# A change to a kernel

A Trainium2 kernel in raw Bass. Each change is traced through the code before it is run; then its result is given, and at the end why.

## The inputs

From the reference program:

~~~python
D_MODEL = 1024
BATCH = 1
SEQ = 512
DEPTH = 1
GRID_W = 64
CTX_LEN = 256
NORM_EPS = 1e-6
N_MOD = 6
NA_HEADS = 16
NA_HEAD_DIM = 64
NA_WIDTH = NA_HEADS * NA_HEAD_DIM
NA_KH = 8
NA_KW = 16
ROPE_BASE = 10000.0
SSD_WIDTH = 2 * D_MODEL
SSD_HEAD_DIM = 64
SSD_HEADS = SSD_WIDTH // SSD_HEAD_DIM
SSD_GROUPS = 4
SSD_STATE = 128
SSD_CONV = 5
SSD_CHUNK = 128
SSD_XBC = SSD_WIDTH + 2 * SSD_GROUPS * SSD_STATE
N_EXPERTS = 16
EXPERT_FF = 2048
EC_CAPACITY_FACTOR = 2
IN_COLS = 3 * NA_WIDTH + SSD_WIDTH + SSD_XBC + 2 * SSD_HEADS + 2 * D_MODEL
DEPTH_2 = 2
HEAD_DIM = 64
N_HEADS = D_MODEL // HEAD_DIM
N_HEADS_A = N_HEADS // 4
N_HEADS_B = N_HEADS // 4
N_HEADS_C = N_HEADS - N_HEADS_A - N_HEADS_B
WIDTH_A = N_HEADS_A * HEAD_DIM
WIDTH_B = N_HEADS_B * HEAD_DIM
WIDTH_C = N_HEADS_C * HEAD_DIM
DIFF_DIM = HEAD_DIM // 2
ROPE_THETA = 500000.0
ROPE_FRACTION = 4
Q_BLOCK = 128
MOBA_BLOCK = 256
MOBA_TOPK = 3
MOBA_Q_CHUNK = 32
SW_BLOCK = 128
CONV_WIDTH = 3
EPS = 1e-6
def setup_inputs(seed=0):
    out = dict(first_inputs(seed))
    for name, value in second_inputs(seed + 1).items():
        if name != "x":
            out[name + "_2"] = value
    return out
def setup_inputs(seed=0):
    import zlib
    import numpy as np
    out = dict(_drawn_inputs(seed))
    spreads = {}
    factors = {'norm_post_ffn': 7.358,
     'na_rpb': 8.0,
     'ssd_d_skip': 3.347,
     'g_mix_2': 3.477,
     'lambda_k1_2': 4.677,
     'lambda_q2_2': 3.232,
     'lambda_k2_2': 3.15,
     'g_diff_2': 5.768,
     'g_ffn_2': 3.087,
     'conv_b_2': 5.911,
     'g_final_2': 2.839}
    for name, (base, spread) in spreads.items():
        noise = np.random.default_rng([zlib.crc32(name.encode()), seed]).standard_normal(out[name].shape)
        drawn = base * np.exp(spread * noise) if base else spread * noise
        out[name] = jnp.asarray(drawn.astype(out[name].dtype))
    for name, factor in factors.items():
        out[name] = (out[name] * factor).astype(out[name].dtype)
    return out
~~~

## The kernel

This version passes the check below. Parts that the changes do not touch are left out, as marked.

~~~python
import itertools
import math
import numpy as np
import concourse.bass as bass
from concourse import mybir
from contextlib import ExitStack
F32 = mybir.dt.float32
I32 = mybir.dt.int32
ALU = mybir.AluOpType
ACT = mybir.ActivationFunctionType
AX = mybir.AxisListType
EPS = 1e-6
NEG = -1e30
MAGIC = 12582912.0
WSLOT = 2048
# ... lines 16 to 18 left out
    parts, at, n = [], {}, 0
# ... lines 20 to 22 left out
        at[name] = (n, n + a.shape[1])
# ... lines 24 to 26 left out
        at[group] = (sum(b - a for g, (a, b) in at.items() if len(g) == 1), n)
# ... lines 28 to 64 left out
        self.at, self.count, self.final = {}, {}, False
    def restart(self):
        self.count, self.final = {}, True
    def up(self, sem, *keys, by=1):
        v = self.count.get(id(sem), 0) + by
        self.count[id(sem)] = v
        for k in keys:
            assert self.at.setdefault(k, (sem, v)) == (sem, v), k
        return sem, by
    def now(self, sem, back=0):
        return sem, max(self.count.get(id(sem), 1) - back, 1)
# ... lines 76 to 87 left out
class Pool:
# ... lines 89 to 92 left out
        self.n, self.taken, self.user, self.held = 0, {}, {}, set()
    def take(self, key, among=None):
        free = [k for k in among or range(len(self.bufs)) if k not in self.held]
        k = min(free, key=lambda k: self.taken.get(k, k - 100))
        self.n += 1
        before, self.taken[k], self.user[k], self.place[key] = self.user.get(k), self.n, key, k
        return self.bufs[k], before
    def hold(self, *keys):
        self.held.update(self.place[key] for key in keys)
    def let(self, *keys):
        for key in keys:
            self.n += 1
            self.taken[self.place[key]] = self.n
            self.held.discard(self.place[key])
    def of(self, key):
        return self.bufs[self.place.get(key, 0)]
# ... lines 109 to 139 left out
def build(nc, A, out):
    ctx = ExitStack()
    with ctx:
# ... lines 143 to 145 left out
        def S(name):
            if name not in sems:
                sems[name] = ctx.enter_context(nc.semaphore(name))
            return sems[name]
        M = Marks()
        up, at, now, mark = M.up, M.get, M.now, M.mark
        def sb(a, n):
            return arena[:, a:a + n]
        def r3(ap, n):
            return ap.rearrange("p (a b) -> p a b", b=n)
# ... lines 156 to 179 left out
        NW = 5
        WR = place(NW * WSLOT)
# ... lines 182 to 187 left out
        BASE = top[0]
# ... lines 189 to 193 left out
        PS = Pool([psum[:, 512 * i:512 * i + 512] for i in range(8)])
        PALL, PA, PG = list(range(8)), [3, 4, 5, 6, 7], [0, 1, 2]
# ... lines 196 to 200 left out
        W = ring([WR[:, i * WSLOT:(i + 1) * WSLOT] for i in range(NW)])
        slots = list(range(NW))
        def sp_block(sp, key, nk, n, src):
            buf, before = W.take(key, slots)
            if before:
                sp.wait_ge(*at("wfree", before))
            sp.dma_start(r3(buf[:, 0:nk * n], n), src).then_inc(*up(S(f"w_in{W.place[key]}"), ("wfull", key), by=16))
        def sp_cols(sp, nm, src, rows, c0, n, r0=0):
# ... lines 209 to 213 left out
        def wt(nm, kt, n):
            step = WSLOT // n
            return W.of((nm, kt // step))[:, (kt % step) * n:(kt % step + 1) * n]
        def open_bank(pe, key, pool):
            bank, before = PS.take(key, pool)
            if before:
                pe.wait_ge(*at("free", before))
            return bank
        def shaped(bank, l, r):
            return bank[0:math.prod(l.shape[1:]), 0:math.prod(r.shape[1:])]
        def pe_gemm(pe, nm, nkt, n, outs, stat, mov, pool, done):
            step = WSLOT // n
            for idx, i in enumerate(outs):
                b = open_bank(pe, (nm, i), pool)
                for kt in range(nkt):
                    if idx == 0 and kt % step == 0:
                        pe.wait_ge(*at("wfull", (nm, kt // step)))
# ... lines 231 to 306 left out
        def act_tile_sums(act, nm, X, i, junk, halves=(0, 1)):
# ... lines 308 to 319 left out
        def act_tile_rows(act, nm, X, i, xn):
            act.wait_ge(*at("rx", nm, i))
            act.activation(xn[:, i, 512:1024], X[:, i, 512:1024], ACT.Copy, bias=0.0, scale=rx[:, i:i + 1]).then_inc(*up(S("act_xn"), ("xn", nm, i, 1)))
        def pe_tile_turn(pe, nm, i, xn, pools):
            for h in range(2):
                key = (nm, "T", i, h)
                b = open_bank(pe, key, pools[h])
                pe.wait_ge(*at("xn", nm, i, h))
                for c in range(4):
                    t = pe.transpose(b[:, c * 128:(c + 1) * 128], xn[:, i, h * 512 + c * 128:h * 512 + (c + 1) * 128], ident)
                t.then_inc(*up(S("pe_turn"), ("full", key)))
# ... lines 331 to 358 left out
        HT = r3(sb(BASE, 6144), 768)
        PB = BASE + 6144
# ... lines 361 to 385 left out
        def pe_ada_product(pe, chunk, half):
            a = ("ada", chunk, half)
            b = open_bank(pe, a, PALL)
            for kt in range(8):
                if kt % 4 == 0:
                    pe.wait_ge(*at("wfull", (a, kt // 4)))
                g = kt % 4
                mm = pe.matmul(b[32 * g:32 * g + 32, :], cv3[:, kt, :], wt(a, kt, 512), start=kt < 4, stop=kt > 3)
                if kt % 4 == 3:
                    mm.then_inc(*up(S("pe_ada"), ("wfree", (a, kt // 4)), ("full", a) if kt == 7 else ("half", a)))
# ... lines 396 to 405 left out
        def dve_ada_cols(dve, chunk, half, gain=None):
# ... lines 407 to 441 left out
        def turned_x(e, turned, j):
            e.wait_ge(*at("full", ("HT", "x", j)))
            turned(e, "x", j, j, PS.of(("HT", "x", j)), HT[:, j, 0:512], True)
        def turned_c(e, turned, jp):
            e.wait_ge(*at("full", ("HT", "c", jp)))
# ... lines 447 to 469 left out
        def act_scaled(act, nm, i, src, dst):
            act.activation(dst, src, ACT.Copy, bias=0.0, scale=ssq_of[nm][0][:, i:i + 1]).then_inc(*up(S("act_xn"), ("xn", nm, i)))
# ... lines 472 to 657 left out
        def pe_conv(pe, nm, i, pool):
            parts = ((1, 0, 512),) if nm == "CF" else ((1, 0, 512), (2, 512, 768))
            for part, a, z in parts:
                b = open_bank(pe, (nm, i, part), pool)
                for kt in range(8):
                    if i == 0 and part == 1 and kt % 4 == 0:
                        pe.wait_ge(*at("wfull", (nm, kt // 4)))
                    if nm == "BF" and i == 0:
                        pe.wait_ge(*at("HT", *(("x", kt) if part == 1 else ("c", kt // 2))))
# ... lines 667 to 671 left out
        def act_pad(act, nm, i):
# ... lines 673 to 675 left out
            act.activation(pad[:, 2:514], PS.of((nm, i, 1))[:, 0:512], ACT.Copy, bias=0.0, scale=1.0).then_inc(
# ... lines 677 to 680 left out
            act.activation(pad[:, 518:774], PS.of((nm, i, 2))[:, 0:256], ACT.Copy, bias=0.0, scale=1.0).then_inc(
# ... lines 682 to 749 left out
        def pe_dt(pe):
            pe.wait_ge(*at("wfull", ("dt", 0)))
            w = r3(W.of(("dt", 0))[:, 0:512], 64)
            for n, (a, z) in enumerate(((0, 512), (512, 768))):
# ... lines 754 to 757 left out
                mm.then_inc(*up(S("pe_dt"), ("full", ("dtT", n)), *([("wfree", ("dt", 0))] if n else [])))
# ... lines 759 to 797 left out
        def dve_dt(dve):
# ... lines 799 to 814 left out
            dve.tensor_tensor(acs, acs, atot, ALU.subtract).then_inc(*up(v))
# ... lines 816 to 829 left out
            dve.tensor_copy(ac3[:, :, 32:64], r3(b[:, 192:384], 32)).then_inc(*up(v, ("free", "ac"), ("ac",)))
# ... lines 831 to 833 left out
            dve.tensor_tensor(wst, atot, acs, ALU.subtract).then_inc(*up(v, ("wsa",)))
            dve.tensor_scalar(lnd, dt[:, 0:256], 1e-37, None, ALU.max).then_inc(*up(v, ("dtmin",)))
            dve.tensor_tensor(early, con("uge"), ident, ALU.subtract).then_inc(*up(v))
# ... lines 837 to 843 left out
            dve.tensor_tensor(acs[:, 0:256], lnd, acs[:, 0:256], ALU.subtract).then_inc(*up(v, ("aclog",)))
# ... lines 845 to 870 left out
        def act_turn_x(act, g, i):
# ... lines 872 to 876 left out
            act.activation(xs2[g % 2][:, 4:6, i * 128:(i + 1) * 128], r3(PS.of(key)[:, 0:256], 128), ACT.Copy, bias=0.0, scale=1.0).then_inc(
# ... lines 878 to 1087 left out
        def act_finish(act, g, part):
            for i in (2 * part, 2 * part + 1):
# ... lines 1090 to 1093 left out
                act.activation(yTb[t % 2], PS.of(key), ACT.Copy, bias=0.0, scale=gssd[:, t:t + 1]).then_inc(*up(S("act_fin"), ("free", key)))
# ... lines 1095 to 1249 left out
        def pe_att_2(pe, J, pool):
# ... lines 1251 to 1266 left out
            def values(i, u):
# ... lines 1268 to 1283 left out
                mm.then_inc(*up(S("pe_value"), ("full", ("o2", J.id, p))))
# ... lines 1285 to 1290 left out
            def let(i, u):
                if u.last and u.two:
                    PS.let(("o2", J.id, u.pair))
            yield from att2_steps(J, (5, let), (2, turn), (3, values), (4, means), (0, scores))
        def act_att_2(act, J):
# ... lines 1296 to 1300 left out
            def turned(i, u):
                for c, h in u.turns:
                    if h == 1:
# ... lines 1304 to 1307 left out
                        act.activation(J.turned(u, h), blocks(PS.of(key)[:, 0:u.nk]), ACT.Copy, bias=0.0, scale=1.0).then_inc(
                            *up(S("act_pt"), ("free", key), ("PT2", J.id, i, c)))
            def outs(i, u):
                p = u.pair
                if u.last and u.two:
                    act.wait_ge(*at("full", ("o2", J.id, p)))
                    if p:
                        act.wait_ge(*at("full", ("hm", J.id, p - 1)))
                    act.activation(hsq, PS.of(("o2", J.id, p)), ACT.Square, bias=0.0, scale=0.125).then_inc(*up(S("act_heads"), ("hsq", J.id, p)))
                elif u.last and p % 2:
                    act.wait_ge(*at("full", ("o2", J.id, p)))
# ... lines 1319 to 1321 left out
                    for n, (d, b) in enumerate(pieces):
                        keys = [("free", ("o2", J.id, p)), ("oT2", J.id, p)] if n == len(pieces) - 1 else []
                        act.activation(d, b, ACT.Copy, bias=0.0, scale=1.0).then_inc(*up(S("act_oT"), *keys))
# ... lines 1325 to 1334 left out
        def dve_att_2(dve, J):
# ... lines 1336 to 1371 left out
            def outs(i, u):
                p = u.pair
                if u.last and not u.two and p % 2 == 0:
                    dve.wait_ge(*at("full", ("o2", J.id, p)))
# ... lines 1376 to 1381 left out
            def heads(i, u):
# ... lines 1383 to 1395 left out
                dve.scalar_tensor_tensor(out=oT2[:, p, :], in0=PS.of(("o2", J.id, p)), scalar=J.gain, in1=hy, op0=ALU.mult, op1=ALU.mult).then_inc(
# ... lines 1397 to 1404 left out
        def pe_rope_proj(pe, nm, i, src, key, pool):
            b = open_bank(pe, (key, "raw"), pool)
            if i == 0:
                pe.wait_ge(*at("wfull", (nm, 0)))
# ... lines 1409 to 1411 left out
        def act_rope(act, key, tmp, prev, scale):
# ... lines 1413 to 1415 left out
            act.activation(tmp[0], PS.of((key, "raw")), ACT.Copy, bias=0.0, scale=scale).then_inc(*up(S("act_raw"), ("free", (key, "raw")), ("raw", key)))
# ... lines 1417 to 1419 left out
        def dve_rope(dve, key, tmp, sin, half, dests, before=()):
# ... lines 1421 to 1465 left out
        nacos, nasin, near, edge = con("nacos"), con("nasin"), con("near"), con("edge")
# ... lines 1467 to 1473 left out
        class Near:
# ... lines 1475 to 1497 left out
            def values(self, u):
                V = nv2[u.n // 2]
                left = lambda j: lambda h: V[:, j, 64 * (4 * (u.n % 2) + 2 * u.r + h):64 * (4 * (u.n % 2) + 2 * u.r + h) + 64]
# ... lines 1501 to 1544 left out
        def pool_near_mid(pool, p):
            for c in range(2):
                if p:
                    pool.wait_ge(*at("max2", "na", 4 * p - 1, c))
                for e in range(2):
                    keys = [("near_tab", p, c, 1)] if e else []
                    pool.tensor_tensor(r3(ntab[c][1][:, 128 * e:128 * e + 128], 16), r3(braw[c], 32)[:, :, 16 * e:16 * e + 16],
                                       rep(near[:, 16 * e:16 * e + 16], 8), ALU.add).then_inc(*up(S("pool_near"), *keys))
# ... lines 1553 to 1559 left out
        def pe_na_qk(pe, n, pool):
            for r in range(4):
                nm, i = ("qk"[r // 2], n), r % 2
                mm = pe_rope_proj(pe, nm, i, HT, ("na", n, r), pool)
                mm.then_inc(*up(S("pe_qk"), ("full", (("na", n, r), "raw")), *([("wfree", (nm, 0))] if r == 1 else [])))
                if r > 1:
# ... lines 1566 to 1568 left out
                    mm.then_inc(*up(S("pe_qk"), ("full", ("kc", n, i)), *([("wfree", (nm, 0))] if r == 3 else [])))
                yield
        def act_by_blocks(act):
            act.wait_ge(*at("gone", 3, "pe"))
            for kt in range(1, 8, 2):
                act.activation(HTn[:, kt, :].rearrange("p (g r c) -> p g r c", g=4, r=8), HT[:, kt, 0:512].rearrange("p (r g c) -> p g r c", g=4, r=8),
                               ACT.Copy, bias=0.0, scale=1.0).then_inc(*up(S("act_htn"), ("HTn", kt)))
        def dve_by_blocks(dve):
            dve.wait_ge(*at("gone", 3, "pe"))
            for kt in range(0, 8, 2):
                dve.tensor_copy(HTn[:, kt, :].rearrange("p (g r c) -> p g r c", g=4, r=8), HT[:, kt, 0:512].rearrange("p (r g c) -> p g r c", g=4, r=8)).then_inc(
# ... lines 1580 to 1598 left out
        def act_na_qk(act, n):
            if n == 0:
                wait_all(act, SET0)
            for r in range(4):
                act_rope(act, ("na", n, r), ntmp[r % 2], na_prev(n, r), 0.125 if r < 2 else 1.0)
                if r > 1:
                    act.wait_ge(*at("full", ("kc", n, r - 2)))
                    wait_all(act, keys_read(n))
                    act.activation(sb(nk2[n % 2] + 896 * (r - 2) + 640, 256), PS.of(("kc", n, r - 2))[:, 0:256], ACT.Copy, bias=0.0, scale=1.0).then_inc(
                        *up(S("act_raw"), ("free", ("kc", n, r - 2)), ("kcs", n, r - 2)))
                yield
        def act_na_v(act, m):
            if m == 0:
                act.wait_ge(*at("gone", 3, "pool"))
            for i in range(6):
                if i % 2:
                    key = (("v", m), i)
                    act.wait_ge(*at("full", key))
                    act.activation(nv2[m][:, i, :], PS.of(key), ACT.Copy, bias=0.0, scale=1.0).then_inc(*up(S("act_v"), ("free", key), ("V", m, i)))
# ... lines 1618 to 1626 left out
        def dve_na_qk(dve, n, after=None):
# ... lines 1628 to 1684 left out
        def act_branch_ssd(act):
            for half in range(2):
                for n, _ in enumerate(act_gates(act, "s", half)):
                    if half == 0 and n == 2:
                        wait_all(act, [*ROWS_END, ("full", ("s2", "na", last_unit(NEAR.units, 2), 1)), ("roped", ("na", 3, 3)), ("full", ("o2", "na", 3))])
# ... lines 1690 to 1740 left out
        X = r3(sb(BASE, 4096), 1024)
        HTm = r3(sb(SB + 11264, 4096), 512)
        HT2 = r3(sb(PB, 4096), 512)
# ... lines 1744 to 1876 left out
        def dve_lambdas(dve):
# ... lines 1878 to 1885 left out
            dve.tensor_tensor(lamv[:, 8:10], lamv[:, 6:8], lamv[:, 4:6], ALU.subtract).then_inc(*up(v))
# ... lines 1887 to 1903 left out
        def pe_logits(pe, i, pools):
# ... lines 1905 to 1908 left out
            for h in range(2):
                pe.wait_ge(*at("HT", "r1", i, h))
# ... lines 1911 to 1943 left out
        def act_router(act):
            act.wait_ge(*at("logmax"))
            act.activation(aff, aff, ACT.Exp, bias=0.0, scale=1.0).then_inc(*up(S("act_router"), ("affe",)))
            for i in range(4):
                for hf_ in range(2):
                    act.wait_ge(*at("full", ("h2", i, hf_)))
                    act.activation(h2[:, i, hf_ * 512:hf_ * 512 + 512], PS.of(("h2", i, hf_)), ACT.Copy, bias=0.0, scale=1.0).then_inc(
                        *up(S("act_h2"), ("free", ("h2", i, hf_)), ("h2", i, hf_)))
        def dve_router(dve):
# ... lines 1953 to 1957 left out
            dve.tensor_tensor(r3(aff, 16), b, bc(sv16[:, 0:4], 16), ALU.subtract).then_inc(*up(v, ("free", "logits"), ("logmax",)))
# ... lines 1959 to 1965 left out
            for n in range(8):
                left = wrk[0:16, :] if n else PS.of("affT")[0:16, :]
                if n:
                    dve.wait_ge(*now(v))
                dve.max(m8[0:16, :], left).then_inc(*up(v))
                dve.wait_ge(*now(v))
                dve.match_replace(wrk[0:16, :], m8[0:16, :], left, -1.0).then_inc(*up(v, *([("taken",)] if n == 7 else [] if n else [("free", "affT")])))
# ... lines 1973 to 2017 left out
        def act_gather(act, m):
            key = ("xg", m, 1)
            act.wait_ge(*at("full", key))
            act.activation(xgb[:, 4:8, :], r3(PS.of(key), 128), ACT.Copy, bias=0.0, scale=1.0).then_inc(*up(S("act_xg"), ("free", key), ("xgs", m, 1)))
# ... lines 2022 to 2024 left out
            act.activation(PTm[m % 2], PS.of(("PT", m)), ACT.Copy, bias=0.0, scale=1.0).then_inc(*up(S("act_PT"), ("free", ("PT", m)), ("PTm", m)))
# ... lines 2026 to 2078 left out
        def act_X_back(act):
            for key in ((("e", 0, 1, "g", 0), 0), (("e", 0, 1, "g", 1), 0), (("d", 7, 0), 7)):
                act.wait_ge(*at("wfull" if key[0][0] == "d" else "wfree", key))
# ... lines 2082 to 2101 left out
        def sp_last_halves(sp):
            bufs = []
            for j in range(2):
                buf, before = W.take((("d", 7, j), 7), slots)
                sp.wait_ge(*at("wfree", before))
                bufs.append(r3(buf, 1024))
            for n in range(2):
                for j in range(2):
                    src = A["w_exp_down"][14 + j][1792:2048, HALF[n]].rearrange("(p k) n -> p k n", k=2)
                    if n:
                        sp.dma_start(bufs[j][:, :, HALF[1]], src).then_inc(*up(S(f"w_in{W.place[(('d', 7, j), 7)]}"), ("wfull", (("d", 7, j), 7)), by=16))
                    else:
                        sp.dma_start(bufs[j][:, :, HALF[0]], src).then_inc(*up(S("vec_in0" if j else "consts_in"), ("first_half", j), by=16))
        def pe_pair(pe, names, nkb, lhs, key):
            banks = [open_bank(pe, (key, n), PALL) for n in range(2)]
            for kb in range(nkb):
# ... lines 2118 to 2120 left out
                for j in range(2):
                    pe.wait_ge(*at("wfull", (names[j], kb)))
# ... lines 2123 to 2134 left out
        def pe_last_products(pe, banks, lhs):
            for n in range(2):
                for j in range(2):
                    pe.wait_ge(*(at("wfull", (("d", 7, j), 7)) if n else at("first_half", j)))
# ... lines 2139 to 2177 left out
        def act_experts(act, m):
# ... lines 2179 to 2192 left out
            for n in range(1 if m == 7 else 2):
                key = (("yo", m), n)
                act.wait_ge(*at("full", key))
                act.activation(yob[:, n * 512:n * 512 + 512], PS.of(key), ACT.Copy, bias=0.0, scale=1.0).then_inc(
# ... lines 2197 to 2299 left out
        pads3, padrows = [sb(o + 516 * i, 514) for i in range(4)], r3(sb(o, 2064), 516); o += 2064
        accs3 = [sb(o + 512 * i, 512) for i in range(4)]; o += 2048
        xnb = r3(sb(o - 4112, 4096), 1024)
        QT = [r3(sb(o + 2048 * i, 2048), 128) for i in range(2)]
        QS = [r3(sb(o + 4096 + 1024 * i, 1024), 256) for i in range(3)]
# ... lines 2305 to 2327 left out
        def pe_qk_2(pe, L, n, pool):
            for r in range(4):
                nm, i = (("q2", "k2")[r // 2], L, n), r % 2
                mm = pe_rope_proj(pe, nm, i, HT2, rope2(L, n, r), pool)
                mm.then_inc(*up(S("pe_qk"), ("full", (rope2(L, n, r), "raw")), *([("wfree", (nm, 0))] if i else [])))
                yield
        V_ORDER = (0, 2, 1, 3)
        def pe_v_2(pe, L, n, pool, order=range(4)):
# ... lines 2336 to 2343 left out
        def act_v_2(act, L, n, i):
            if i % 2:
                key = (("v2", L, n), i)
                act.wait_ge(*at("full", key))
                if n > 1:
                    act.wait_ge(*at("full", ("o2", L, 2 * n - 3)))
                act.activation(sets2[n % 2][2][:, i, :], PS.of(key)[:, 0:256], ACT.Copy, bias=0.0, scale=1.0).then_inc(
                    *up(S("act_v"), ("free", key), ("V2", L, n, i)))
        def dve_v_2(dve, L, n, i):
            if i % 2 == 0:
                key = (("v2", L, n), i)
                dve.wait_ge(*at("full", key))
                if n > 1:
                    dve.wait_ge(*at("full", ("o2", L, 2 * n - 3)))
# ... lines 2358 to 2387 left out
        def pe_first_2(pe, L, nm, v, tiles):
            for i in tiles:
                for h in range(2):
                    pe.wait_ge(*at("HT", nm, i, h))
# ... lines 2392 to 2395 left out
        def pe_first_of_0(pe):
            v = pe_v_2(pe, 0, 0, PALL)
            for i in range(4):
                pe_tile_turn(pe, "r2", i, h2, (PALL, PALL))
# ... lines 2400 to 2410 left out
        class Causal:
# ... lines 2412 to 2431 left out
            def turned_before(self, u):
                return [("full", ("o2", self.id, u.pair - 2))] if u.pair > 1 else []
            def values_ready(self, u):
                return [("V2", self.id, u.n, j) for j in (2, 3)]
            def values(self, u):
                V = sets2[u.n % 2][2]
# ... lines 2438 to 2449 left out
        def sp_out_2(sp, L, kt0, nk):
            for half in range(2):
                sp_cols(sp, ("wo", L, kt0, half), A["w_out_2"][L], 128 * nk, 512 * half, 512, r0=kt0)
                yield from idle(4)
        def pe_out_2(pe, L, pool):
            for j in (4, 5):
                pe.wait_ge(*at("oT2", L, j))
            for half in range(2):
                yield from pe_gemm(pe, ("wo", L, 0, half), 6, 512, range(4), lambda i, kt, w: oT2[:, kt, i * 128:(i + 1) * 128],
                                   lambda i, kt, w: w, pool, "pe_out2")
        def dve_out_2(dve, L):
            for half in range(2):
                for i in range(4):
                    key, d = (("wo", L, 0, half), i), X[:, i, HALF[half]]
# ... lines 2464 to 2466 left out
        def pe_last_out_2(pe, L):
            for j in (6, 7):
                pe.wait_ge(*at("oT2", L, j))
            for i in range(4):
                for half in range(2):
                    nm = ("wo", L, 6, half)
                    b = open_bank(pe, (nm, i), PALL)
                    if i == 0:
                        pe.wait_ge(*at("wfull", (nm, 0)))
                    for kt in range(2):
                        mm = pe.matmul(b, oT2[:, 6 + kt, i * 128:(i + 1) * 128], wt(nm, kt, 512), start=kt == 0, stop=kt == 1)
                    mm.then_inc(*up(S("pe_out2"), ("full", (nm, i)), *([("wfree", (nm, 0))] if i == 3 else [])))
                if i > 1:
                    pe_tile_turn(pe, ("f", L), i - 2, xnb, (PALL, PALL))
            mark(("attn_end", L), S("pe_out2"))
        def act_last_out_2(act, L):
            nm = ("f", L)
            for i in range(6):
                if i > 1:
                    act_tile_cols(act, nm, i - 2, 1, HT2, mlp_scale(L), None)
                if i < 4:
                    act_tile_sums(act, nm, X, i, junk3)
                if 0 < i < 5:
                    act_tile_rows(act, nm, X, i - 1, xnb)
        def dve_last_out_2(dve, L):
            nm = ("f", L)
            for i in range(6):
                if i < 4:
                    for half in range(2):
                        key, d = (("wo", L, 6, half), i), X[:, i, HALF[half]]
                        dve.wait_ge(*at("full", key))
                        dve.wait_ge(*at("Xo", L, half, i))
                        dve.tensor_tensor(d, PS.of(key), d, ALU.add).then_inc(*up(S("dve_X"), ("free", key), ("X", nm, i, half)))
                if i > 1:
                    dve_tile_cols(dve, nm, i - 2, 0, HT2, mlp_scale(L), None)
                if 0 < i < 5:
                    dve_tile_rows(dve, nm, X, i - 1, xnb)
        UPS = [(s, i) for s in range(11) for i in range(4)]
        def sp_mlp(sp, L):
            Wu = A["w_up_2"][L]
            for s in range(11):
                for kg in range(2):
                    key = (("up", L, s), kg)
                    buf, before = W.take(key, slots)
                    if before:
                        sp.wait_ge(*at("wfree", before))
                    for v in range(2):
                        sp.dma_start(r3(buf, 512)[:, :, 256 * v:256 * v + 256],
                                     Wu[kg * 512:kg * 512 + 512, 2816 * v + 256 * s:2816 * v + 256 * s + 256].rearrange("(k p) n -> p k n", p=128)).then_inc(
                            *up(S(f"w_in{W.place[key]}"), ("wfull", key) if v else ("whalf", key), by=16))
            Wd = A["w_down_2"][L].rearrange("(h q p) n -> p q h n", h=2, q=11)
            for d in range(2):
                for q in range(11):
# ... lines 2520 to 2526 stand in the diff
        DSTEPS += [(k, q) for q in range(4, 8) for k in DORDER] + [(k, q) for k in DORDER for q in range(8, 11)]
        def d_block(L, d, q, h, half):
            return r3(W.of((("dn", L, d), q)), 1024)[:, h, HALF[half]]
        def d_act(d, kt, far):
            i = d + 2 * far
            return actT[:, kt, 128 * i:128 * i + 128]
        def d_sum(d, q, t):
            return DT[(11 * d + q) % 4][:, 512 * t:512 * t + 512]
        def d_act_sum(d, q, t):
            return DS[(11 * d + q) % 4][:, 128 * t:128 * t + 128]
        def pe_down_product(pe, L, d, k, q):
            act_ = {1: d_act(d, q, 0), 2: d_act(d, q + 11, 0), 3: d_act_sum(d, q, 2), 4: d_act(d, q + 11, 1),
                    5: d_act_sum(d, q, 0), 6: d_act_sum(d, q, 1), 7: d_act(d, q, 1)}[k]
            if k in (4, 5, 6):
                w = d_sum(d, q, {5: 0, 6: 1, 4: 2}[k])
            else:
                w = d_block(L, d, q, int(k in (2, 3)), int(k in (3, 7)))
            b = open_bank(pe, ("dp", L, d, k), PALL) if q == 0 else PS.of(("dp", L, d, k))
            if k == 1:
                pe.wait_ge(*at("wfull", (("dn", L, d), q)))
                pe.wait_ge(*at("act", L, q))
            elif k == 2:
                pe.wait_ge(*at("act", L, q + 11))
            elif k == 6:
                pe.wait_ge(*at("DS", L, d, q))
            mm = pe.matmul(b, act_, w, start=q == 0, stop=q == 10)
            keys = [("full", ("dp", L, d, k))] if q == 10 else []
            if k == 7:
                keys += [("wfree", (("dn", L, d), q)), ("dused", L, 11 * d + q)]
            if keys:
                mm.then_inc(*up(S("pe_down"), *keys))
        def pe_down(pe, L, d, between=lambda q: None):
            for k, q in DSTEPS:
# ... lines 2560 to 2566 stand in the diff
            return 4 * s + 2 * v + b
        def q_weight(L, p, k, kt):
            s, v = QUADS[p]
            if k in QSUM:
                return QT[p % 2][:, 4 * QSUM[k] + kt, :]
            c = 256 * v + (128 if k == 3 else 0)
            return wt(("up", L, s), kt if k == 1 else 4 + kt, 512)[:, c:c + 128]
        def q_tokens(k, kt):
            return {1: HT2[:, kt, 0:256], 2: HT2[:, 4 + kt, 0:256], 3: QS[2][:, kt, :], 4: HT2[:, 4 + kt, 256:512],
                    5: QS[0][:, kt, :], 6: QS[1][:, kt, :], 7: HT2[:, kt, 256:512]}[k]
        def pe_up_product(pe, L, p, k, b, *keys):
            for kt in range(4):
                mm = pe.matmul(b, q_weight(L, p, k, kt), q_tokens(k, kt), start=kt == 0, stop=kt == 3)
            if keys:
                mm.then_inc(*up(S("pe_up"), *keys))
        def pe_up_quad(pe, L, p):
            s, v = QUADS[p]
            left, right = slice(0, 256), slice(256, 512)
            b = open_bank(pe, ("u1", L, p), PALL)
            pe.wait_ge(*at("wfull", (("up", L, s), 0)))
            pe_up_product(pe, L, p, 1, b[:, left], ("full", ("u1", L, p)))
            b = open_bank(pe, ("u26", L, p), PALL)
# ... lines 2589 to 2643 stand in the diff
                    act_gate(act, L, b - 3)
                    act_gate(act, L, b - 2)
        def act_down_copy(act, L, d):
            key = ("dp", L, d, 1)
            act.wait_ge(*at("full", key))
            if d:
                act.wait_ge(*at("dout", L, 0))
            act.activation(ht, PS.of(key), ACT.Copy, bias=0.0, scale=1.0).then_inc(*up(S("act_pad"), ("free", key), ("d1", L, d)))
        def act_gate(act, L, n):
            s, i = UPS[n]
            ti = ti_of(s, i)
            act.wait_ge(*at("padread", L, n))
            act.activation(accs3[n % 4], accs3[n % 4], ACT.Silu, bias=vcb[:, 24 + L * 44 + ti:24 + L * 44 + ti + 1], scale=1.0).then_inc(
                *up(S("act_gate2"), ("gate2", L, n)))
# ... lines 2658 to 2671 stand in the diff
                s0, i0 = UPS[n - 4]
                pool.wait_ge(*at("act", L, 2 * s0 + i0 % 2))
            pool.tensor_scalar(accs3[n % 4], pads3[n % 4][:, 0:512], w3(L, 0, ti_of(s, i)), None, ALU.mult).then_inc(*up(S("pool_acc"), ("acc3", L, n)))
        def dve_mlp(dve, L):
            v = S("dve_quad")
            for i in (2, 3):
                dve.wait_ge(*at("HT", ("f", L), i, 0))
                dve.wait_ge(*at("HT", ("f", L), i, 1))
            for k in range(4):
# ... lines 2681 to 2712 stand in the diff
            key = ("u26", L, p)
            dve.wait_ge(*at("s1", L, p))
            dve.wait_ge(*at("full", key))
            dve.tensor_tensor(q_pads(p, 2, 258), r3(PS.of(key), 256), rep(pads3[q_unit(p, 1) % 4][:, 2:258], 2), ALU.add).then_inc(
                *up(S("dve_quad"), ("free", key), ("c11", L, p)))
        def dve_quad_late(dve, L, p):
            v, pad = S("dve_quad"), pads3[q_unit(p, 1) % 4]
            near, far = pad[:, 2:258], pad[:, 258:514]
            four, seven = ("u45", L, p), ("u73", L, p)
            dve.wait_ge(*at("c11", L, p))
            dve.wait_ge(*at("full", seven))
            dve.tensor_tensor(far, PS.of(seven)[:, 0:256], near, ALU.add).then_inc(*up(v, ("c2", L, p)))
            dve.wait_ge(*at("full", four))
            dve.tensor_tensor(near, PS.of(four)[:, 256:512], near, ALU.add).then_inc(*up(v, ("c1", L, p)))
            dve.wait_ge(*at("c2", L, p))
            dve.tensor_tensor(q_pads(p, 258, 514), r3(PS.of(four), 256), rep(far, 2), ALU.add).then_inc(*up(v, ("free", four)))
            dve.wait_ge(*at("c1", L, p))
            dve.tensor_tensor(near, PS.of(seven)[:, 256:512], near, ALU.add).then_inc(*up(v, ("free", seven), ("c22", L, p)))
        def dve_quad_sum(dve, L, p, k):
            s, v = QUADS[p]
            nm, q, d = ("up", L, s), QT[p % 2], S("dve_quad")
            left = [r3(W.of((nm, h)), 512)[:, :, 256 * v:256 * v + 128] for h in range(2)]
            right = [r3(W.of((nm, h)), 512)[:, :, 256 * v + 128:256 * v + 256] for h in range(2)]
            q1, q2, q3, q4 = (q[:, 4 * t:4 * t + 4, :] for t in range(4))
            if k == 5:
                for h in range(2):
                    dve.wait_ge(*at("wfull", (nm, h)))
                if p > 1:
                    dve.wait_ge(*at("full", ("u73", L, p - 2)))
                dve.tensor_tensor(q1, right[0], left[0], ALU.subtract).then_inc(*up(d, ("Q", L, p, 5)))
            elif k == 7:
                dve.tensor_tensor(q3, right[1], right[0], ALU.subtract).then_inc(*up(d, ("Q", L, p, 7)))
            elif k == 6:
                dve.wait_ge(*at("Q", L, p, 5))
                dve.tensor_tensor(q2, right[1], q1, ALU.subtract).then_inc(*up(d, ("Q", L, p, 6)))
            else:
                dve.wait_ge(*at("Q", L, p, 6))
                dve.tensor_tensor(q4, left[1], q2, ALU.subtract).then_inc(*up(d, ("Q", L, p, 4)))
        def dve_taps(dve, L, n):
            s, i = UPS[n]
            ti, ac, pad = ti_of(s, i), accs3[n % 4], pads3[n % 4]
            dve.wait_ge(*at("acc3", L, n))
            dve.scalar_tensor_tensor(out=ac, in0=pad[:, 1:513], scalar=w3(L, 1, ti), in1=ac, op0=ALU.mult, op1=ALU.add).then_inc(*up(S("dve_acc")))
            dve.wait_ge(*now(S("dve_acc")))
            dve.scalar_tensor_tensor(out=ac, in0=pad[:, 2:514], scalar=w3(L, 2, ti), in1=ac, op0=ALU.mult, op1=ALU.add).then_inc(
                *up(S("dve_acc"), ("padread", L, n)))
            if i > 1:
                dve.wait_ge(*at("gate2", L, n - 2))
                dve.wait_ge(*now(S("dve_acc")))
                dve.scalar_tensor_tensor(out=actT[:, 2 * s + i - 2, :], in0=ac, scalar=vcb[:, 24 + L * 44 + ti:24 + L * 44 + ti + 1],
                                         in1=accs3[(n - 2) % 4], op0=ALU.add, op1=ALU.mult).then_inc(*up(S("dve_act"), ("act", L, 2 * s + i - 2)))
        def dve_down_sums(dve, L, d, q):
# ... lines 2765 to 2768 left out
            a11, a12, a21, a22 = (d_act(d, q + 11 * h, far) for far in range(2) for h in range(2))
            dve.wait_ge(*at("wfull", (("dn", L, d), q)))
            if g > 3:
                dve.wait_ge(*at("dused", L, g - 4))
            elif g:
                dve.wait_ge(*at("full", ("u73", L, len(QUADS) - 1)))
            else:
                dve.wait_ge(*at("full", ("u73", L, len(QUADS) - 2)))
            dve.wait_ge(*at("act", L, q + 11))
            dve.tensor_tensor(t1, b12, b11, ALU.subtract).then_inc(*up(v))
            dve.tensor_tensor(s1, a21, a22, ALU.add).then_inc(*up(v, ("DS1", L, d, q)))
            dve.tensor_tensor(b12, b22, b12, ALU.subtract).then_inc(*up(v))
            dve.wait_ge(*at("DS1", L, d, q))
            dve.tensor_tensor(t2, b22, t1, ALU.subtract).then_inc(*up(v, ("DT2", L, d, q)))
            dve.tensor_tensor(s2, s1, a11, ALU.subtract).then_inc(*up(v, ("DS2", L, d, q)))
            dve.tensor_tensor(a21, a11, a21, ALU.subtract).then_inc(*up(v))
            dve.wait_ge(*at("DT2", L, d, q))
            dve.tensor_tensor(t4, b21, t2, ALU.subtract).then_inc(*up(v))
            dve.wait_ge(*at("DS2", L, d, q))
            dve.tensor_tensor(s4, a12, s2, ALU.subtract).then_inc(*up(v, ("DS", L, d, q)))
        def dve_down_out(dve, L, d, nm):
            v, near, far = S("dve_X"), X[:, d, :], X[:, d + 2, :]
            p1, p2, p3, p4, p5, p6, p7 = (("dp", L, d, k) for k in range(1, 8))
            dve.wait_ge(*at("d1", L, d))
            dve.tensor_tensor(near[:, 0:512], ht, near[:, 0:512], ALU.add).then_inc(*up(v))
            dve.wait_ge(*at("full", p2))
            dve.wait_ge(*now(v))
            dve.tensor_tensor(near[:, 0:512], PS.of(p2), near[:, 0:512], ALU.add).then_inc(*up(v, ("free", p2), ("X", nm, d, 0)))
            dve.wait_ge(*at("full", p6))
            dve.tensor_tensor(ht, PS.of(p6), ht, ALU.add).then_inc(*up(v, ("free", p6), ("d16", L, d)))
            dve.wait_ge(*at("full", p5))
            dve.tensor_tensor(near[:, 512:1024], PS.of(p5), near[:, 512:1024], ALU.add).then_inc(*up(v, ("dn1", L, d)))
            dve.tensor_tensor(far[:, 512:1024], PS.of(p5), far[:, 512:1024], ALU.add).then_inc(*up(v, ("free", p5), ("df1", L, d)))
            dve.wait_ge(*at("dn1", L, d))
            dve.tensor_tensor(near[:, 512:1024], ht, near[:, 512:1024], ALU.add).then_inc(*up(v, ("dn2", L, d)))
            dve.tensor_tensor(far[:, 0:512], ht, far[:, 0:512], ALU.add).then_inc(*up(v, ("df0", L, d)))
            dve.wait_ge(*at("full", p3))
            dve.wait_ge(*at("dn2", L, d))
            dve.tensor_tensor(near[:, 512:1024], PS.of(p3), near[:, 512:1024], ALU.add).then_inc(*up(v, ("free", p3), ("X", nm, d, 1)))
            dve.wait_ge(*at("df1", L, d))
            dve.tensor_tensor(far[:, 512:1024], ht, far[:, 512:1024], ALU.add).then_inc(*up(v, ("dout", L, d)))
            dve.wait_ge(*at("full", p4))
            dve.wait_ge(*at("df0", L, d))
            dve.tensor_tensor(far[:, 0:512], PS.of(p4), far[:, 0:512], ALU.add).then_inc(*up(v, ("free", p4), ("df2", L, d)))
            dve.wait_ge(*at("full", p7))
            dve.wait_ge(*at("df2", L, d))
            dve.tensor_tensor(far[:, 0:512], PS.of(p7), far[:, 0:512], ALU.add).then_inc(*up(v, ("X", nm, d + 2, 0)))
            dve.wait_ge(*at("dout", L, d))
            dve.tensor_tensor(far[:, 512:1024], PS.of(p7), far[:, 512:1024], ALU.add).then_inc(*up(v, ("free", p7), ("X", nm, d + 2, 1)))
# ... lines 2818 to 2824 left out
        def pe_between(pe):
            nm, v = ("a", 1), pe_v_2(pe, 1, 0, PALL, V_ORDER)
            def turned(q):
                if q in (4, 5):
                    pe_tile_turn(pe, nm, 2 * q - 8, xnb, ([spare_bank()], [spare_bank()]))
# ... lines 2830 to 2834 left out
            for i in (1, 3):
                pe_tile_turn(pe, nm, i, xnb, (PALL, PALL))
                pe_first_2(pe, 1, nm, v, (i,))
        def act_between(act):
# ... lines 2839 to 2841 left out
            for i in (0, 2):
                act_tile_sums(act, nm, X, i, junk3)
                act_tile_rows(act, nm, X, i, xnb)
            for i in (0, 2):
                act_tile_cols(act, nm, i, 1, HT2, attn_scale(1), None)
            act_down_copy(act, 0, 1)
            for i in (1, 3):
                act_tile_sums(act, nm, X, i, junk3)
                act_tile_rows(act, nm, X, i, xnb)
            act_tile_cols(act, nm, 1, 1, HT2, attn_scale(1), None)
            act_tile_cols(act, nm, 3, 1, HT2, attn_scale(1), None)
# ... lines 2853 to 2855 left out
        def dve_between(dve):
            nm = ("a", 1)
            dve_down_first(dve, 0, nm)
            for i in (0, 2):
                dve_tile_rows(dve, nm, X, i, xnb)
            for q in range(4, 7):
                dve_down_sums(dve, 0, 1, q)
            dve_tile_cols(dve, nm, 0, 0, HT2, attn_scale(1), None)
            dve_down_sums(dve, 0, 1, 7)
            dve_tile_cols(dve, nm, 2, 0, HT2, attn_scale(1), None)
# ... lines 2866 to 2932 left out
        def pe_program(pe):
            pe_start(pe)
            weave(pe_bc(pe), pe_ada_rest(pe), 1)
            banks = PALL[:]
# ... lines 2937 to 3068 left out
    consts, at = shape_constants()
# ... lines 3070 to 3080 left out
~~~

## The check

Each version is built for the chip and then run in the instruction-level simulator with its race detector on. The run must end, and the outputs must be finite and agree with the reference within bounds. A version can fail by a data race, a semaphore race, a deadlock, NaN or inf, wrong values, a read of memory that it has not written, or a refusal by the build. The simulator fills memory that was never written with NaN and refuses most reads of bytes that still belong to an earlier tile. The race detector takes semaphore waits and drains, with what follows from them, as order. Queue order serves between TensorE's matmuls and transposes, except in the row-tile case below; on another engine it does not order a compute instruction's write after an earlier compute instruction's read, whatever the distance. It also counts as data races, when nothing orders them, two engines on one PSUM bank and 32-partition quadrant, reads included; two matmuls from different row tiles of one tiling mode into one bank and quadrant; and two Pool instructions in which different Q7 cores both read or both write the same 16 partitions, the cores being counted from each operand's start partition. A wait on an engine's compute instruction covers its earlier compute instructions. Most reads of SBUF or PSUM bytes last written under another tensor's name are refused, padding included.

## Change 1, to the kernel above

~~~diff
--- before.py
+++ after.py
@@ -2520,7 +2520,7 @@
                     sp_block(sp, (("dn", L, d), q), 2, 1024, Wd[:, q])
         def pe_mlp(pe, L):
             pe_up_first(pe, L)
-            for p in range(len(QUADS)):
+            for p in range(2, len(QUADS)):
                 pe_up_quad(pe, L, p)
         DORDER = (1, 2, 6, 5, 3, 4, 7)
         DSTEPS = [(k, q) for q in range(4) for k in (1, 2)] + [(k, q) for q in range(4) for k in DORDER[2:]]
@@ -2560,7 +2560,7 @@
                 pe_down_product(pe, L, d, k, q)
                 if k == 7:
                     between(q)
-        QUADS = [(s, v) for s in range(1, 11) for v in range(2)]
+        QUADS = [(s, v) for s in range(11) for v in range(2)]
         QSUM = {5: 0, 6: 1, 7: 2, 4: 3}
         def q_unit(p, b):
             s, v = QUADS[p]
@@ -2589,55 +2589,62 @@
             pe.wait_ge(*at("wfull", (("up", L, s), 1)))
             pe_up_product(pe, L, p, 2, b[:, left])
             pe.wait_ge(*at("Q", L, p, 6))
-            if p == 0:
-                pe.wait_ge(*at("QS", L, 2))
             pe_up_product(pe, L, p, 6, b[:, right], ("full", ("u26", L, p)))
             b = open_bank(pe, ("u45", L, p), PALL)
             pe.wait_ge(*at("Q", L, p, 4))
             pe_up_product(pe, L, p, 4, b[:, left])
             pe_up_product(pe, L, p, 5, b[:, right], ("full", ("u45", L, p)))
             b = open_bank(pe, ("u73", L, p), PALL)
-            if p == 0:
-                pe.wait_ge(*at("QS", L, 3))
             pe_up_product(pe, L, p, 7, b[:, left])
             pe_up_product(pe, L, p, 3, b[:, right], ("full", ("u73", L, p)), *([("wfree", (("up", L, s), h)) for h in range(2)] if v else []))
         def pe_up_first(pe, L):
-            nm = ("up", L, 0)
-            banks = [open_bank(pe, (nm, i), PALL) for i in range(4)]
-            for t in range(2):
-                for i in range(4):
-                    if t == 0 and 0 < i < 3:
-                        pe_tile_turn(pe, ("f", L), i + 1, xnb, (PALL, PALL))
-                    for kt in range(8):
-                        if i == 0 and kt % 4 == 0:
-                            if t == 0:
-                                pe.wait_ge(*at("wfull", (nm, kt // 4)))
-                            for x in (2 * t, 2 * t + 1):
-                                pe.wait_ge(*at("HT", ("f", L), x, kt // 4))
-                        mm = pe.matmul(banks[i][:, 256 * t:256 * t + 256], wt(nm, kt, 512)[:, i * 128:(i + 1) * 128], HT2[:, kt, 256 * t:256 * t + 256],
-                                       start=kt == 0, stop=kt == 7)
-                        keys = [("wfree", (nm, kt // 4))] if t and i == 3 and kt % 4 == 3 else []
-                        if t and kt == 7:
-                            keys.append(("full", (nm, i)))
-                        if keys:
-                            mm.then_inc(*up(S("pe_up"), *keys))
+            b = {}
+            left, right = slice(0, 256), slice(256, 512)
+            for p in range(2):
+                for nm in ("u1", "u26"):
+                    b[nm, p] = open_bank(pe, (nm, L, p), PALL)
+            for h in range(2):
+                pe.wait_ge(*at("wfull", (("up", L, 0), h)))
+                for x in range(2):
+                    pe.wait_ge(*at("HT", ("f", L), x, h))
+            for p in range(2):
+                pe_up_product(pe, L, p, 1, b["u1", p][:, left], ("full", ("u1", L, p)))
+                pe_up_product(pe, L, p, 2, b["u26", p][:, left])
+                pe_tile_turn(pe, ("f", L), p + 2, xnb, (PALL, PALL))
+            for p in range(2):
+                b["u45", p] = open_bank(pe, ("u45", L, p), PALL)
+                if p == 0:
+                    for x in (2, 3):
+                        pe.wait_ge(*at("HT", ("f", L), x, 1))
+                pe.wait_ge(*at("Q", L, p, 4))
+                pe_up_product(pe, L, p, 4, b["u45", p][:, left])
+            pe.wait_ge(*at("QS", L, 1))
+            for p in range(2):
+                pe_up_product(pe, L, p, 5, b["u45", p][:, right], ("full", ("u45", L, p)))
+            pe.wait_ge(*at("QS", L, 4))
+            for p in range(2):
+                pe_up_product(pe, L, p, 6, b["u26", p][:, right], ("full", ("u26", L, p)))
+            for p in range(2):
+                b["u73", p] = open_bank(pe, ("u73", L, p), PALL)
+                if p == 0:
+                    pe.wait_ge(*at("QS", L, 3))
+                pe_up_product(pe, L, p, 7, b["u73", p][:, left])
+            pe.wait_ge(*at("QS", L, 2))
+            for p in range(2):
+                pe_up_product(pe, L, p, 3, b["u73", p][:, right], ("full", ("u73", L, p)), *([("wfree", (("up", L, 0), h)) for h in range(2)] if p else []))
         def acc_slot(s, i):
             return (4 * s + i) % 4
         def ti_of(s, i):
             return 22 * (i // 2) + 2 * s + i % 2
         def act_mlp(act, L):
-            for n in range(4):
-                key = (("up", L, 0), n)
-                act.wait_ge(*at("full", key))
-                if n == 0:
-                    act.wait_ge(*at("padz", L))
-                act.activation(pads3[n][:, 2:514], PS.of(key), ACT.Copy, bias=0.0, scale=1.0).then_inc(*up(S("act_pad"), ("free", key), ("pad3", L, n)))
-                if n > 1:
-                    act_gate(act, L, n - 2)
             for p, (s, v) in enumerate(QUADS):
                 b = q_unit(p, 1)
                 act.wait_ge(*at("full", ("u1", L, p)))
-                act.wait_ge(*at("padread", L, b - 4))
+                if p > 1:
+                    act.wait_ge(*at("padread", L, b - 4))
+                else:
+                    act.wait_ge(*at("full", (("f", L), "T", p + 1, 1)))
+                    act.wait_ge(*at("padz", L))
                 act.activation(pads3[b % 4][:, 2:258], PS.of(("u1", L, p))[:, 0:256], ACT.Copy, bias=0.0, scale=1.0).then_inc(
                     *up(S("act_pad"), ("free", ("u1", L, p)), ("s1", L, p)))
                 if v:
@@ -2658,14 +2665,29 @@
         def w3(L, q, ti):
             return vcw2[:, L * 132 + q * 44 + ti:L * 132 + q * 44 + ti + 1]
         def pool_mlp(pool, L):
-            for n in range(4):
-                pool.wait_ge(*at("pad3", L, n))
-                pool_tap(pool, L, n)
+            pool_first_sums(pool, L)
             for p in range(len(QUADS)):
                 pool.wait_ge(*at("c11", L, p))
                 pool.wait_ge(*at("c22", L, p))
                 for b in range(2):
                     pool_tap(pool, L, q_unit(p, b))
+        def pool_first_sums(pool, L):
+            nm, v = ("up", L, 0), S("pool_acc")
+            pool.wait_ge(*at("full", ("o2", L, 7)))
+            for half in range(2):
+                pool.wait_ge(*at("full", (("wo", L, 0, half), 3)))
+            for h in range(2):
+                pool.wait_ge(*at("wfull", (nm, h)))
+            for p in range(2):
+                left = [r3(W.of((nm, h)), 512)[:, :, 256 * p:256 * p + 128] for h in range(2)]
+                right = [r3(W.of((nm, h)), 512)[:, :, 256 * p + 128:256 * p + 256] for h in range(2)]
+                q1, q2, q3, q4 = (QT[p][:, 4 * t:4 * t + 4, :] for t in range(4))
+                pool.tensor_tensor(q1, right[0], left[0], ALU.subtract).then_inc(*up(v, ("Q", L, p, 5)))
+                pool.wait_ge(*now(v))
+                pool.tensor_tensor(q2, right[1], q1, ALU.subtract).then_inc(*up(v, ("Q", L, p, 6)))
+                pool.tensor_tensor(q3, right[1], right[0], ALU.subtract).then_inc(*up(v, ("Q", L, p, 7)))
+                pool.wait_ge(*at("Q", L, p, 6))
+                pool.tensor_tensor(q4, left[1], q2, ALU.subtract).then_inc(*up(v, ("Q", L, p, 4)))
         def pool_tap(pool, L, n):
             s, i = UPS[n]
             if n > 3:
@@ -2681,32 +2703,37 @@
                 dve.memset(pads3[k][:, 0:2], 0.0).then_inc(*up(S("dve_pad0")))
             mark(("padz", L), S("dve_pad0"))
             near, far = [HT2[:, 4 * k:4 * k + 4, 0:256] for k in range(2)], [HT2[:, 4 * k:4 * k + 4, 256:512] for k in range(2)]
-            dve.tensor_tensor(QS[0], far[0], far[1], ALU.add).then_inc(*up(v))
-            dve.wait_ge(*now(v))
-            dve.tensor_tensor(QS[1], QS[0], near[0], ALU.subtract).then_inc(*up(v))
-            dve.wait_ge(*now(v))
+            dve.tensor_tensor(QS[0], far[0], far[1], ALU.add).then_inc(*up(v, ("QS", L, 1)))
+            dve.wait_ge(*at("QS", L, 1))
+            dve.tensor_tensor(QS[1], QS[0], near[0], ALU.subtract).then_inc(*up(v, ("QS", L, 4)))
+            dve.tensor_tensor(far[0], near[0], far[0], ALU.subtract).then_inc(*up(v, ("QS", L, 3)))
+            dve.wait_ge(*at("QS", L, 4))
             dve.tensor_tensor(QS[2], near[1], QS[1], ALU.subtract).then_inc(*up(v, ("QS", L, 2)))
-            for k in (5, 7, 6, 4):
-                dve_quad_sum(dve, L, 0, k)
-            for n in range(4):
-                if n == 3:
-                    dve.wait_ge(*at("full", (("up", L, 0), 3)))
-                    dve.tensor_tensor(far[0], near[0], far[0], ALU.subtract).then_inc(*up(v, ("QS", L, 3)))
-                dve_taps(dve, L, n)
-            for p in range(len(QUADS) + 1):
-                if p:
-                    dve_quad_late(dve, L, p - 1)
+            for p in range(2):
+                dve_quad_early(dve, L, p)
+            dve_quad_sums(dve, L, 2)
+            for p in range(2):
+                dve_quad_late(dve, L, p)
+            for b in range(2):
+                dve_taps(dve, L, q_unit(0, b))
+            dve_quad_sums(dve, L, 3)
+            dve_quad_early(dve, L, 2)
+            for b in range(2):
+                dve_taps(dve, L, q_unit(1, b))
+            for p in range(3, len(QUADS) + 1):
+                dve_quad_late(dve, L, p - 1)
                 if p == len(QUADS):
                     for q in range(3):
                         dve_down_sums(dve, L, 0, q)
                 if p + 1 < len(QUADS):
-                    for k in (5, 7, 6, 4):
-                        dve_quad_sum(dve, L, p + 1, k)
-                if p:
-                    for b in range(2):
-                        dve_taps(dve, L, q_unit(p - 1, b))
+                    dve_quad_sums(dve, L, p + 1)
+                for b in range(2):
+                    dve_taps(dve, L, q_unit(p - 1, b))
                 if p < len(QUADS):
                     dve_quad_early(dve, L, p)
+        def dve_quad_sums(dve, L, p):
+            for k in (5, 7, 6, 4):
+                dve_quad_sum(dve, L, p, k)
         def q_pads(p, x, z):
             return padrows[:, q_unit(p, 0) % 4:q_unit(p, 0) % 4 + 2, x:z]
         def dve_quad_early(dve, L, p):
~~~

### Trace

1. The diff, in order.
 - `pe_mlp` runs `pe_up_quad` from p=2.
 - `QUADS` starts at s=0 (22 entries instead of 20).
 - `pe_up_quad` loses its two `p == 0` waits on ("QS",L,2) and ("QS",L,3).
 - `pe_up_first` now issues the seven products for p=0 and 1, with banks u1, u26, u45, u73 and the turns of tiles 2 and 3 among them.
 - `act_mlp` loses its four full-width copies; p=0 and 1 wait on a turn and on `padz`.
 - `pool_mlp` gains `pool_first_sums`, writing QT[0] and QT[1] and counting on `pool_acc`; the tap loop over `pad3` goes.
 - `dve_mlp` is reordered, `far[0]` is overwritten earlier, and `dve_quad_sums` is a wrapper.

2. Indices after the `QUADS` change. `q_unit(p,b)` is 4s+2v+b: p=0 gives units 0 and 1, p=1 gives 2 and 3, p=2 gives 4 and 5, p=21 gives 42 and 43. Weight columns are 256v plus 128 for b=1, which is unit i=2v+b of `UPS`. The down sums wait on u73 of `len(QUADS)-1`=21 and `-2`=20, formerly 19 and 18, with the same parity for QT. The count agrees.

3. The token sums. Does the in-place write of `far[0]` meet an unordered reader? QS[0] reads far[0] and counts ("QS",L,1); `dve.wait_ge(*at("QS", L, 1))` precedes `dve.tensor_tensor(far[0], near[0], far[0], ...)`. PE reads that region only through k=7, after `at("QS", L, 3)`. k=4 reads `HT2[:, 4 + kt, 256:512]`, which is far[1] and unchanged. k=5 waits for QS 1, k=6 for QS 4 and k=3 for QS 2, each matching its operand in `q_tokens`. For p≥2, PE queue order follows those waits. Closed.

4. The weight sums on Pool. q2 reads q1 after `pool.wait_ge(*now(v))`; q4 reads q2 after `at("Q", L, p, 6)`. All operands are SBUF, as Pool needs, and span the same partitions. PE waits for ("Q",L,p,4), the last of the four, which covers q1, q2 and q3. The slots of ("up",L,0) are freed by the p=1 k=3 product, after that wait, so no reload overtakes Pool's reads. What else lies in the QT bytes during attention is in left-out lines; the waits on o2 pair 7 and on both `wo` halves are all that is printed.

5. Pads over `xnb`. Pads begin where `xnb` begins; pad 1 is columns 516 to 1030 and pad 3 is 1548 to 2062. The p=0 copy writes 518 to 774, in row 0, after the turn of tile 1. The p=1 copy writes 1550 to 1806, in row 1, after the turn of tile 2. Both also wait for `padz`, which DVE counts after ("HT",("f",L),2 and 3, both halves). So ("s1",L,0) needs the turns of tiles 2 and 3; PE issues both before the u45 opens, so this alone makes no cycle.

6. The PSUM takes of `pe_up_first`, by hand. `take` chooses the bank with the smallest `taken`, so with all eight banks in PALL it goes round in order of age. The twelve takes of `pe_last_out_2` and the eight of `pe_out_2` leave the ages in take order, if nothing is held. Number the next takes:
 - take 1: u1 p=0, bank A
 - take 2: u26 p=0, bank B
 - take 3: u1 p=1, bank C
 - take 4: u26 p=1, bank D
 - takes 5, 6: turn of tile 2, banks E and F
 - takes 7, 8: turn of tile 3, banks G and H
 - take 9: u45 p=0, bank A
 - take 10: u45 p=1, bank B

 The first eight replace `wo` and turn banks of earlier tiles, whose readers do not depend on this function. Take 9 waits on ("free",("u1",L,0)), counted by the ACT copy of p=0, which step 5 shows can run.

7. Take 10: can bank B be free there? `open_bank` emits `pe.wait_ge(*at("free", before))` with before=("u26",L,0). That mark is counted in one printed place, `dve_quad_early`: `*up(S("dve_quad"), ("free", key), ("c11", L, p))`. Ahead of it stands `dve.wait_ge(*at("full", key))` with key ("u26",L,0). That full mark comes from `pe_up_product(pe, L, p, 6, b["u26", p][:, right], ("full", ("u26", L, p)))`, in the third p loop. Take 10 is in the second loop, at p=1, ahead of it on the PE queue.

 So PE waits for DVE's early step of p=0, and that step waits for a PE product queued behind the wait.

8. Could another increment satisfy the wait? The mark is an absolute count on `dve_quad`, set at the early step. Within this MLP DVE adds four before it (QS 1, 4, 3, 2) and the early step is the fifth. DVE stops at its wait for u26, so the count stays one short. The Trainium skill's PSUM page says that matmuls start and complete in program order, so product 6 cannot pass the blocked wait.

9. Would a held bank change this? With one bank held, seven rotate: take 8 gets u1's bank for the turn of tile 3. Its free mark needs `padz`, which needs the HT of tile 3, which needs that turn; this also blocks. A bank held on entry does not rescue the order. In the replaced code the four first banks and four turn banks were all that was opened before the first full marks, so no bank came round early.

10. The remaining places. In steady state `pe_up_quad` opens u1, u26, u45 and u73 in turn, and u26 is completed before u45 opens, so its reuse eight takes later has no such cycle. The DVE tail loop from p=3 does late p-1, sums p+1, taps p-1, early p; `dve_quad_sums(3)` waits on u73 of p=1, which the late step has already awaited. ACT's `padread` of b-4 applies from p=2, and for p=2 and 3 it is counted by the taps of units 1 and 3. No further fault is seen.

11. Weighing. The QT overlap of step 4 cannot be settled from the printed lines and is only possible. The circular wait of step 7 follows from the take order on every schedule and already arises at L=0. The forecast is that PE stops at the opening of u45 for p=1 while DVE stops at u26 for p=0, and the run never ends.

Verdict before the run: it deadlocks (chance of passing: 4 in 100).

### Result

The version deadlocked.

~~~text
DeadlockException: Deadlock detected!
simulate(): machine quiescent with 8 timeline(s) still parked — deadlock:
  Core 0: DVE waits for PE, PE waits for DVE.
  Core 0: DVE is stuck at I-15369 (TensorTensor, kernel.py:2743): pe_up (Sem145) is 2 and must be >= 5. PE I-8614 (Matmult, kernel.py:2579) would add 1, but comes 8 instructions after I-8605, where PE is stuck; 173 more instructions would add to it.
  Core 0: PE is stuck at I-8605 (EventSemaphore, just before kernel.py:2579): dve_quad (Sem240) is 4 and must be >= 5. DVE I-15369 (TensorTensor, kernel.py:2743) would add 1, but DVE is stuck at it; 735 more instructions would add to it.
  Core 0: PL is stuck at I-22156 (EventSemaphore, just before kernel.py:2696): dve_quad (Sem240) is 4 and must be >= 5. DVE I-15369 (TensorTensor, kernel.py:2743) would add 1, but DVE is stuck at it; 735 more instructions would add to it.
  Core 0: SP is stuck at I-1049 (DMACopy, kernel.py:2514): pe_up (Sem145) is 2 and must be >= 8. PE I-8614 (Matmult, kernel.py:2579) would add 1, but comes 8 instructions after I-8605, where PE is stuck; 173 more instructions would add to it.
  Core 0: ACT is stuck at I-20778 (Activation, kernel.py:2663): dve_acc (Sem241) is 0 and must be >= 2. DVE I-15401 (TensorScalarPtr, kernel.py:2782) would add 1, but comes 18 instructions after I-15369, where DVE is stuck; 175 more instructions would add to it.
~~~

## Trying a fix

Step 7 found it: DVE needs `pe_up` 5, which is u26 of p=0; PE needs `dve_quad` 5, which is that bank's free mark, to open u45 of p=1. Opening both u1 banks first gives u45 banks that ACT frees without u26.

~~~diff
--- before.py
+++ after.py
@@ -2601,6 +2601,6 @@
             b = {}
             left, right = slice(0, 256), slice(256, 512)
-            for p in range(2):
-                for nm in ("u1", "u26"):
+            for nm in ("u1", "u26"):
+                for p in range(2):
                     b[nm, p] = open_bank(pe, (nm, L, p), PALL)
             for h in range(2):
~~~

Takes 9 and 10 now reuse the u1 banks; ACT, stopped at its first gate, had already copied both. The two u73 takes reuse the u26 banks after both products 6 are queued, and DVE's two early steps free them. The number of takes is unchanged, so later reuse keeps its distance. The remaining risk is a race that the deadlock hid, above all Pool's early writes of QT over bytes whose other users are not printed. Chance of passing: 80 in 100.

The patched version passed the check.

The run confirms that with u1 opened for both p first, the cycle is gone and nothing behind it failed the check; the patched version was not run on a chip. The patch cures the fault and keeps the whole change, adding no wait of its own. It gives up one thing: u73 of p=0 takes the u26 bank of p=0, so its k=7 product waits for DVE's early step. No other printed place needs mending.

## Why change 1 failed

The deciding rule is the code's: `take` hands out the least recently taken bank and `open_bank` makes PE wait for its last user's free mark. A reused bank must therefore have a release that needs no product queued behind that wait. The replaced `pe_up_first` opened only four unit banks and four turn banks before its full marks, so none came round early. The wait cycle is in the program, so a chip would hang too (not run).

The trace in hindsight. Step 7 decided it, with step 6's takes and step 8's counts.

Step 4 rested on left-out lines about what else lies in QT's bytes; the patched version keeps `pool_first_sums`, so the checker finds nothing there. Step 6 assumed no bank held on entry; the printed stall at count 4 of 5 fits that.

Step 7 miscounts the loops: take 10 is in the third loop over p of `pe_up_first` and the k=6 product in the fifth, but the order it argues from is right.

To carry over. When an engine takes banks or buffers from a rotating pool, number the takes and check that the release each reuse waits for does not depend on an instruction queued behind that wait on the same engine.
